# A change to a kernel

A Trainium2 kernel in raw Bass. Each change is traced through the code before it is run; then its result is given, and at the end why.

## The inputs

From the reference program:

~~~python
D_MODEL = 1024
BATCH = 1
SEQ = 256
DEPTH = 1
DEC_BATCH = 8
DEC_SEQ = 1
PAST_LEN = 2048
PAGE_SIZE = 128
SSD_HEADS = 16
SSD_HEADDIM = 64
SSD_D = SSD_HEADS * SSD_HEADDIM
SSD_GROUPS = 2
D_STATE = 128
CONV_W = 4
CONV_DIM = SSD_D + 2 * SSD_GROUPS * D_STATE
SSD_CHUNK = 64
HG_HEADS = 8
HG_DK = 128
HG_DV = 128
HG_D = HG_HEADS * HG_DV
HG_CHUNK = 32
D_MIX = SSD_D + HG_D
IN_SPLITS = (SSD_D, CONV_DIM, SSD_HEADS, HG_HEADS * HG_DK, HG_HEADS * HG_DK, HG_D, HG_D)
IN_COLS = sum(IN_SPLITS)
N_EGROUPS = 4
EXPERTS_PER_GROUP = 4
N_EXPERTS = N_EGROUPS * EXPERTS_PER_GROUP
EXPERT_FF = 512
TOP_K = 2
PLE_DIM = 256
EPS = 1e-6
kernel_name = 'hybrid_ssd_hgrn2_hmoe_decode_step'
~~~

The reference program's inputs, by name, type and shape:

~~~text
x_prompt: float32 [1, 256, 1024]
x_sample: float32 [8, 1, 1024]
state_ssm: float32 [1, 8, 16, 64, 128]
state_conv: float32 [1, 8, 3, 1536]
state_hgrn: float32 [1, 8, 8, 128, 128]
p_prompt: float32 [1, 1, 256, 256]
p_sample: float32 [1, 8, 1, 256]
norm_mix_w: float32 [1, 1024]
w_in: float32 [1, 1024, 6672]
conv_w: float32 [1, 4, 1536]
conv_b: float32 [1, 1536]
dt_bias: float32 [1, 16]
a_log: float32 [1, 16]
d_skip: float32 [1, 16]
ssd_norm_w: float32 [1, 1024]
lb_logits: float32 [2, 1024]
hg_norm_w: float32 [1, 1024]
w_out: float32 [1, 2048, 1024]
norm_ffn_w: float32 [1, 1024]
w_router_group: float32 [1, 1024, 4]
b_router_group: float32 [1, 4]
w_router_expert: float32 [1, 1024, 16]
b_router_expert: float32 [1, 4, 4]
w_exp_gate: float32 [1, 16, 1024, 512]
w_exp_up: float32 [1, 16, 1024, 512]
w_exp_down: float32 [1, 16, 512, 1024]
norm_ple_w: float32 [1, 1024]
w_ple_gate: float32 [1, 1024, 1024]
w_ple_proj: float32 [1, 256, 1024]
final_norm_w: float32 [1024]
~~~

## The kernel

This version passes the check below. Parts that the changes do not touch are left out, as marked.

~~~python
from contextlib import ExitStack
import concourse.bass as bass
import numpy as np
from concourse import mybir
ALU = mybir.AluOpType
ACT = mybir.ActivationFunctionType
AX = mybir.AxisListType
F32 = mybir.dt.float32
BF16 = mybir.dt.bfloat16
P = 128
D = 1024
NP_, NS = 256, 8
T = NP_ + NS
# ... lines 14 to 19 left out
HH, DK, DV = 8, 128, 128
# ... lines 21 to 32 left out
EPS = 1e-6
ARENA = 43400
TOK = [(0, 128), (128, 128), (256, 8)]
BIG = 1e30
C_Z, C_X, C_DT, C_Q = 0, SD, SD + CONV, SD + CONV + H
# ... lines 38 to 44 stand in the diff
LATE_ORDER = [k + 4 * half for k in range(4) for half in range(2)]
K_ID, K_CAUSAL, K_ONES, K_AFTER, K_LM, K_W4 = 0, 128, 256, 512, 640, 640 + 1024
K_IOTA = K_W4 + 4
K_TOK = K_IOTA + 384
K_EPS = K_TOK + 3
K_HALF = K_EPS + 1
K_N = K_HALF + 1
# ... lines 52 to 54 left out
def constants():
    i = np.arange(P)
    row, col = i[:, None], i[None, :]
    c = np.zeros((P, K_N), np.float32)
    c[:, K_ID:K_ID + P] = row == col
    c[:, K_CAUSAL:K_CAUSAL + P] = row <= col
# ... lines 61 to 70 stand in the diff
    c[:, K_EPS] = EPS
    c[:, K_HALF] = i >= CAP
    return np.concatenate([c, np.zeros((P, ZEROS), np.float32)], axis=1)
class JobList:
    def __init__(self):
        self.at = {}
    def add(self, *name):
        self.at[name] = len(self.at)
# ... lines 79 to 101 left out
def make_jobs():
# ... lines 103 to 120 left out
    for tt in range(2):
        for half in range(2):
# ... lines 123 to 131 left out
        a.add("st", i)
    for tt in range(2):
        for half in range(2):
            a.add("vtok", tt, half)
    for half in range(2):
# ... lines 137 to 144 stand in the diff
        if h == Y_NORM_AT:
            for g in range(G):
                a.add("yn", g)
        a.add("proj", P_Z + 2 * h)
        if h:
            for name in ("klt", "o", "sth"):
                a.add(name, h - 1)
        a.add("proj", P_Z + 2 * h + 1)
# ... lines 153 to 158 stand in the diff
        v.add("mix", c)
    a.add("norm", 1)
    v.add("rlog")
    v.add("rt")
    for tt in range(3):
        for half in range(2):
# ... lines 165 to 174 left out
    for tt in range(3):
        for half in range(2):
            (v if tt == 1 else a).add("out", tt, half)
    return a, v
def build(nc, ins, outs, consts):
    ja, jv = make_jobs()
# ... lines 181 to 183 left out
    bc_rows = dram("bc_rows", (NS, 2 * G * N))
    v_rows = dram("v_rows", (NS, HH * DV))
# ... lines 186 to 194 left out
    with ctx:
        def sb(name, shape):
            return ctx.enter_context(nc.sbuf_tensor(name, shape, F32))
        def sem(name):
            return ctx.enter_context(nc.semaphore(name))
        K = sb("K", [P, K_N])
        ident = K[:, K_ID:K_ID + P]
        ones = K[:, K_ONES:K_ONES + P]
        eps = K[:, K_EPS:K_EPS + 1]
# ... lines 204 to 210 left out
        def carve(*shape, at=None):
            if at is not None:
                used[0] = at
            n = int(np.prod(shape))
            v = arena[:, used[0]:used[0] + n]
            used[0] += n
            assert used[0] <= ARENA, used[0]
            if len(shape) == 1:
                return v
            names = "abcd"[:len(shape)]
            return v.rearrange(f"p ({' '.join(names)}) -> p {' '.join(names)}",
                               **{c: s for c, s in zip(names, shape)})
        PR = carve(NPROJ, T)
# ... lines 224 to 245 left out
        convu = carve(CT, NS, 3)
# ... lines 247 to 251 left out
        tail, bcs = rows_a[:, 0:CONV], rows_a[0:NS, CONV:CONV + 2 * G * N]
        EMq = [EM, rows_a[:, 0:4 * 384].rearrange("p (h l) -> p h l", h=4)]
        QK = [carve(2, 8, NP_, at=decode)]
        R = carve(2, NP_)
        L = carve(2, NP_)
# ... lines 257 to 265 stand in the diff
        stage_h = carve(HH, DV, at=early)
        vb = carve(2, HH * DV)
        assert used[0] <= early + CT * T
        vss = stage_h[0:NS, :, :].rearrange("p a b -> p (a b)")
        KK = sq
        ysq, osq, ms = PR[:, P_Z:P_Z + 8], PR[:, P_V:P_V + 8], PR[:, P_Q:P_Q + 8]
# ... lines 272 to 316 left out
        ple_in = ([K[:, K_AFTER + T * c:K_AFTER + T * (c + 1)] for c in range(4)] +
# ... lines 318 to 321 left out
        def small(*shape):
            n = int(np.prod(shape))
# ... lines 324 to 345 left out
        DX = small(NS, KT)
        EX = small(NS, KT)
        xds = small(NS, KT)
        yss = small(NS, KT)
# ... lines 350 to 365 left out
        dtx = sq[0:NS, 0:4, :].rearrange("p a b -> p (a b)")[:, 0:D]
        eax = sq[0:NS, 4:8, :].rearrange("p a b -> p (a b)")[:, 0:D]
        bank = [ctx.enter_context(nc.psum_tensor(f"bank{i}", [P, 512], F32)) for i in range(8)]
        a_full, a_took = sem("a_full"), sem("a_took")
        v_full, v_took = sem("v_full"), sem("v_took")
# ... lines 371 to 393 left out
        u1_ready, u1_used = sem("u1_ready"), sem("u1_used")
        store = sem("store")
        hg_sig, hg_fk = sem("hg_sig"), sem("hg_fk")
        drow_ready = sem("drow_ready")
# ... lines 398 to 404 stand in the diff
        u2_ready = sem("u2_ready")
        y_raw, gate_silu, sq_m, sd_m, mixed = (sem("y_raw"), sem("gate_silu"), sem("sq_m"), sem("sd_m"),
                                               sem("mixed"))
        r_in, r_exp = sem("r_in"), sem("r_exp")
# ... lines 409 to 424 left out
        def _(eng):
            eng.dma_start(K[:, :], consts[:, 0:K_N]).then_inc(ld_k, 16)
            for i, (t0, n) in enumerate(TOK):
# ... lines 428 to 432 left out
            for g, c in enumerate(starts):
# ... lines 434 to 437 left out
            def w_out_group(g):
                if g < 2:
                    eng.wait_ge(a_full, ja["proj", 4 * (11 + g) + 3] + 1)
                else:
                    eng.wait_ge(v_full, jv["mix", 2 * (g - 2) + 1] + 1)
# ... lines 443 to 446 left out
            def weights(m, t, ex, h, p, first):
                for k, (name, slot, full, used_by) in enumerate((
# ... lines 449 to 475 left out
            def ple_weights(done):
                eng.dma_start(ptok[:, 0:2], ins["p_prompt"][0, 0].rearrange("(t p) c -> p t c", p=P)).then_inc(done, 16)
                eng.dma_start(ptok[0:NS, 2], ins["p_sample"][0, :, 0]).then_inc(done, 16)
                eng.dma_start(wpp[:, :], w_pp).then_inc(done, 16)
            eng.wait_ge(v_full, jv["os", HH - 1] + 1)
            eng.wait_ge(a_took, ja["sth", HH - 1] + 1)
# ... lines 482 to 487 stand in the diff
            load_up(1)
            w_out_group(3)
            eng.wait_ge(mixed, KT + HH)
            load_down(1)
            eng.wait_ge(v_full, jv["mix", 5] + 1)
            load_up(2)
            eng.wait_ge(v_full, jv["mix", KT - 1] + 1)
# ... lines 495 to 499 left out
            def load_pairs():
# ... lines 501 to 503 left out
                for k in range(TOP_K):
                    r = pair_rows[k * T:(k + 1) * T]
                    eng.dma_start(pairs[:, 0:2, k], r[0:NP_].rearrange("(t p) d -> p t d", p=P)).then_inc(pair_in, 16)
                    eng.dma_start(pairs[0:NS, 2, k], r[NP_:T]).then_inc(pair_in, 16)
# ... lines 508 to 537 left out
            for tt, (t0, n) in enumerate(TOK):
                if tt == 1:
                    eng.wait_ge(v_took, jv["out", tt, 1] + 1)
# ... lines 541 to 546 left out
        def _(eng):
# ... lines 548 to 570 left out
            eng.wait_ge(v_took, jv["bcs"] + 1)
# ... lines 572 to 586 left out
            def s2_load(b):
                eng.dma_start(S2[:, b % 2], ins["state_hgrn"][0, b].rearrange("h k v -> k h v")).then_inc(s2_in[b % 2], 16)
            def s2_store(b):
                eng.wait_ge(s2_new, HH * (b + 1))
                eng.dma_start(outs[7][0, b].rearrange("h k v -> k h v"), S2[:, b % 2]).then_inc(s2_out[b % 2], 16)
            def vb_load(b):
                eng.dma_start(vb[:, b % 2], v_rows[b:b + 1].to_broadcast([P, HH * DV])).then_inc(vb_in[b % 2], 16)
# ... lines 594 to 608 left out
            for b in range(NS):
                s2_store(b)
                if b + 2 < NS:
                    vb_load(b + 2)
                    eng.wait_ge(v_full, jv["os", b] + 1)
# ... lines 614 to 624 left out
            eng.wait_ge(v_full, jv["mix", KT - 1] + 1)
# ... lines 626 to 676 left out
            eng.wait_ge(v_took, jv["idx"] + 1)
# ... lines 678 to 692 left out
        def _(eng):
            mm = nc.tensor.matmul
# ... lines 695 to 701 left out
            def open_v(*name):
                n = jv[name]
                if n >= 4:
                    eng.wait_ge(v_took, n - 3)
                return bank[4 + n % 4]
# ... lines 707 to 721 left out
            nc.tensor.transpose(open_v("prm")[:, 0:R_N], prow[0:R_N], ident[0:R_N, 0:R_N]).then_inc(v_full, 1)
# ... lines 723 to 740 left out
            nc.tensor.transpose(open_v("prmD")[:, 0:KT], drow[0:KT], ident[0:KT, 0:KT]).then_inc(v_full, 1)
# ... lines 742 to 745 left out
            last.then_inc(v_full, 1)
# ... lines 747 to 753 left out
            last.then_inc(v_full, 1)
# ... lines 755 to 759 left out
            last.then_inc(v_full, 1)
            for g in range(G):
                ps = open_v("cb", g)
                mm(ps[:, 0:NP_], CV[:, KT + g, 0:P], CV[:, KT + G + g, 0:NP_], start=True, stop=True)
                mm(ps[:, NP_:384], CV[:, KT + g, P:NP_], CV[:, KT + G + g, P:NP_], start=True, stop=True
                   ).then_inc(v_full, 1)
            eng.wait_ge(dtx_ready, 2)
            ps = open_v("dts")
            for k, src in enumerate((dtx, eax)):
                for f in range(KT):
                    c = (k * KT + f) * NS
                    last = nc.tensor.transpose(ps[:, c:c + NS], src[:, f * P:(f + 1) * P], ident[0:NS, 0:NS])
            last.then_inc(v_full, 1)
            ps = open_a("btok")
            for tt in range(2):
                for g in range(G):
                    last = nc.tensor.transpose(ps[:, (2 * tt + g) * P:(2 * tt + g + 1) * P],
                                               CV[:, KT + g, tt * P:(tt + 1) * P], ident)
# ... lines 778 to 780 left out
            after = K[:, K_AFTER:K_AFTER + P]
            mm(ps[:, 0:H], after, av[:, 0], start=True, stop=False)
            mm(ps[:, 0:H], ones, av[:, 1], start=False, stop=True)
            mm(ps[:, H:2 * H], after, av[:, 1], start=True, stop=True)
            mm(ps[:, 2 * H:3 * H], after, av[:, 0], start=True, stop=True).then_inc(a_full, 1)
            for i in range(3):
                ps = open_a("tail", i)
                for j in range(4):
                    last = nc.tensor.transpose(ps[0:11, j * P:(j + 1) * P], PR[:, 4 * i + j, NP_ - 3:T], ident)
                last.then_inc(a_full, 1)
            for tt in range(2):
                for half in range(2):
                    ps = open_v("xs", tt, half)
                    for j in range(4):
                        last = nc.tensor.transpose(ps[:, j * P:(j + 1) * P],
                                                   CV[:, 4 * half + j, tt * P:(tt + 1) * P], ident)
                    last.then_inc(v_full, 1)
# ... lines 798 to 804 left out
            def diff(q):
                heads = slice(4 * q, 4 * q + 4)
                eng.wait_ge(am_ready, 2)
                for part, (w, tile) in enumerate(((after, 0), (after, 1), (ones, 1))):
                    ps = open_a("diff", q, part)
                    mm(ps[:, :].rearrange("p (h l) -> p h l", h=4), w, AM[:, tile, heads], start=True, stop=True
                       ).then_inc(a_full, 1)
            def y_pair(f):
                ps = open_v("y", f)
                eng.wait_ge(m_ready, 2 * f + 2)
                pair = [(slice(HD * i, HD * i + HD), slice(HD * (2 * f + i), HD * (2 * f + i) + HD),
                         EMq[f // 2 % 2][:, (2 * f + i) % 4]) for i in range(2)]
                for r, c, m in pair:
                    mm(ps[r, 0:NP_], xdt[:, 0, c], m[:, 0:NP_], start=True, stop=False, skip_group_check=True)
                for r, c, m in pair:
                    last = mm(ps[r, P:NP_], xdt[:, 1, c], m[:, NP_:384], start=False, stop=True, skip_group_check=True)
                last.then_inc(v_full, 1)
# ... lines 822 to 827 left out
            for i in range(2):
                ps = open_a("st", i)
                for j in range(4):
                    f = 4 * i + j
                    for tt in range(2):
                        last = mm(ps[:, j * P:(j + 1) * P], xw[:, tt, f * P:(f + 1) * P],
                                  btok[:, tt, (f // 4) * N:(f // 4 + 1) * N], start=(tt == 0), stop=(tt == 1))
                last.then_inc(a_full, 1)
            for tt in range(2):
                for half in range(2):
                    ps = open_a("vtok", tt, half)
                    for j in range(4):
                        last = nc.tensor.transpose(ps[:, j * P:(j + 1) * P],
                                                   PR[:, P_V + 4 * half + j, tt * P:(tt + 1) * P], ident)
# ... lines 842 to 844 left out
            for half in range(2):
                ps = open_a("vs", half)
                for j in range(4):
                    last = nc.tensor.transpose(ps[0:NS, j * P:(j + 1) * P], PR[:, P_V + 4 * half + j, NP_:T], ident)
                last.then_inc(a_full, 1)
            def levels(h):
# ... lines 851 to 874 stand in the diff
                hc = slice(h * P, (h + 1) * P)
                ps = open_a("klt", h)
                eng.wait_ge(kl_ready, h // 2 + 1)
                for tt in range(2):
# ... lines 879 to 885 stand in the diff
                   ).then_inc(a_full, 1)
                ps = open_a("sth", h)
                eng.wait_ge(a_took, ja["klt", h] + 1)
                for tt in range(2):
                    last = mm(ps[:, 0:DV], klt[:, hl, tt], vtok[:, tt, hc], start=(tt == 0), stop=(tt == 1))
                last.then_inc(a_full, 1)
            for h in range(HH):
# ... lines 893 to 895 left out
                if h == Y_NORM_AT:
                    for g in range(G):
                        ps = open_a("yn", g)
                        eng.wait_ge(sq_m, 1)
                        for j in range(4):
                            last = mm(ps[:, 0:T], ones, ysq[:, 4 * g + j], start=(j == 0), stop=(j == 3))
# ... lines 902 to 913 left out
            def mix(c, ks):
                g = c // 2
                s = (13 + g) % 2
                if 0 in ks:
# ... lines 918 to 920 left out
                    ps = open_v("mix", c)
                ps = bank[4 + jv["mix", c] % 4]
                w = W[:, s].rearrange("p (k c) -> p k c", k=16)
                for k in ks:
                    if c == 0 and k >= KT:
                        eng.wait_ge(mixed, k + 1)
                    x = PR[:, k] if k < KT else PR[:, P_F + k - KT]
                    last = mm(ps[:, 0:T], w[:, k, (c % 2) * P:(c % 2) * P + P], x, start=(k == 0), stop=(k == 15))
# ... lines 929 to 934 stand in the diff
                eng.wait_ge(sq_m, 2 + h // 4)
                mm(ps[:, 0:T], ones, osq[:, h], start=True, stop=True).then_inc(a_full, 1)
            for c in range(2, 4):
                mix(c, range(KT))
            for c in range(4):
                mix(c, range(KT, 16))
            def router_part(k):
                ps = open_v("rlog") if k == 0 else bank[4 + jv["rlog"] % 4]
                eng.wait_ge(norm_done, KT + k + 1)
                last = mm(ps[0:20, 0:T], wr[:, k], hT[:, k], start=(k == 0), stop=(k == KT - 1))
                if k == KT - 1:
                    last.then_inc(v_full, 1)
            def turn_factors(ps, col):
                for i, (t0, n) in enumerate(TOK):
                    last = nc.tensor.transpose(ps[0:n, col + i:col + i + 1], rstd[0:1, 1, t0:t0 + n], ident[0:1, 0:1])
# ... lines 950 to 960 left out
            mm(ps[:, 0:T], ones, sq[:, 0], start=True, stop=True).then_inc(a_full, 1)
            def h_row(i, half):
                t0, n = TOK[i]
                ps = open_a("ht", i, half)
                for j in range(4):
                    last = nc.tensor.transpose(ps[0:n, j * P:(j + 1) * P], hT[:, 4 * half + j, t0:t0 + n], ident)
# ... lines 967 to 969 left out
            ps = open_v("rt")
            eng.wait_ge(v_took, jv["rlog"] + 1)
            for i, (t0, n) in enumerate(TOK):
                nc.tensor.transpose(ps[0:n, 20 * i:20 * i + 20], rstd[0:20, 0, t0:t0 + n], ident[0:20, 0:20])
            eng.wait_ge(a_took, ja["norm", 1] + 1)
            turn_factors(ps, 60).then_inc(v_full, 1)
# ... lines 976 to 978 left out
            def keep_busy(ps, times):
                for _ in range(times):
                    mm(ps[:, :], ident, K[:, 0:512], start=True, stop=True)
            eng.wait_ge(counting_ready, 1)
            eng.wait_ge(mt_ready, 2)
            ps = open_v("cnt")
            up_to, every = counting[:, 0:P], counting[:, P:2 * P]
            mm(ps[:, 0:4 * E], up_to, Mt[:, :, :], start=True, stop=False, skip_group_check=True)
            for i in range(3):
                last = mm(ps[:, E * (i + 1):4 * E].rearrange("p (t e) -> p t e", e=E), every,
                          Mt[:, i:i + 1].to_broadcast([P, 3 - i, E]), start=False, stop=(i == 2), skip_group_check=True)
            last.then_inc(v_full, 1)
            halves = [slice(CAP * c, CAP * c + CAP) for c in range(2)]
            ps = open_v("idx")
            eng.wait_ge(oh_ready, 1)
            for i in range(3):
                for c in range(3):
                    for r in halves:
                        last = mm(ps[r, 0:1], OH[:, 0, i], places[:, i, c:c + 1], start=(i == 0 and c == 0),
                                  stop=(i == 2 and c == 2))
            last.then_inc(v_full, 1)
            def table(name, first, turns):
                ps = open_v("tab", name)
                for t in range(first, turns):
                    eng.wait_ge(oh_ready, t + 1)
                    for i in range(3):
                        for r in halves:
                            last = mm(ps[r, RV * (t - first):RV * (t - first + 1)], OH[:, t, i], rv[:, i, t],
                                      start=(i == 0), stop=(i == 2))
                last.then_inc(v_full, 1)
            def over_table(ps):
                for t in range(2 * E):
                    eng.wait_ge(o_oh_ready, t + 1)
                    for i in range(3):
                        last = mm(ps[:, RV * t:RV * (t + 1)], o_OH[:, t % OH_SLOTS, i], rv[:, i, t % E], start=(i == 0), stop=(i == 2))
                    last.then_inc(o_oh_used if t < 2 * E - 1 else o_tab, 1)
            keep_busy(bank[4 + jv["tab", 0] % 4], 3)
            eng.wait_ge(rv_ready, 1)
            table(0, 0, TAB0)
            def gate(m, t, h, p, wait=True):
# ... lines 1019 to 1023 left out
                for k in range(KT):
                    last = mm(bank[p][:, :], o_xgT[:, p, k], wg[:, k], start=(k == 0), stop=(k == KT - 1))
# ... lines 1026 to 1114 left out
            def halves_act(t):
# ... lines 1116 to 1119 left out
                else:
                    eng.wait_ge(v_took, jv["tab", 1] + 1)
# ... lines 1122 to 1215 left out
            for c in range(KT):
# ... lines 1217 to 1222 left out
                last.then_inc(v_full, 1)
# ... lines 1224 to 1241 left out
            turn_factors(ps, 0).then_inc(v_full, 1)
            for half in range(2):
                out_row(open_v("out", 1, half), 1, half).then_inc(v_full, 1)
# ... lines 1245 to 1247 left out
        def _(eng):
            activation = nc.scalar.activation
            def full(*name):
                n = ja[name]
                eng.wait_ge(a_full, n + 1)
                return bank[n % 4]
# ... lines 1254 to 1277 left out
            def proj(n, func=ACT.Copy):
                activation(PR[:, n], full("proj", n)[:, 0:T], func).then_inc(a_took, 1)
# ... lines 1280 to 1293 left out
            activation(ea[0:NS], av[0:NS, 2], ACT.Exp).then_inc(ea_ready, 1)
            for n in range(P_Q, P_Q + 4):
# ... lines 1296 to 1301 left out
            def f_gates(h):
                ps = full("proj", P_F + h)[:, 0:T]
                activation(KK[:, h], ps, ACT.Sigmoid, scale=-1.0).then_inc(hg_sig, 1)
                activation(PR[:, P_F + h], ps, ACT.Sigmoid).then_inc(a_took, 1)
            eng.wait_ge(v_full, jv["dts"] + 1)
            for n in range(P_Q + 4, P_V + 4):
# ... lines 1308 to 1311 left out
                b = n - (P_Q + 5)
                if not 0 <= b < NS:
# ... lines 1314 to 1322 left out
            eng.wait_ge(s1_new, NS * KT)
# ... lines 1324 to 1326 left out
            for q in range(H // 4):
                if q == 1:
                    eng.wait_ge(tail_out, 32)
                if q >= 2:
                    eng.wait_ge(v_full, jv["y", 2 * (q - 2) + 1] + 1)
                em = EMq[q % 2]
                for part in range(3):
                    ps = full("diff", q, part)[:, :].rearrange("p (h l) -> p h l", h=4)
                    if part < 2:
                        activation(em[:, :, NP_ * part:NP_ * part + P], ps, ACT.Exp).then_inc(a_took, 1)
                    else:
                        for j in range(4):
                            last = activation(em[:, j, P:NP_], ps[:, j], ACT.Exp, bias=rest[:, 4 * q + j:4 * q + j + 1])
# ... lines 1340 to 1343 left out
            eng.wait_ge(v_full, jv["y", KT - 1] + 1)
# ... lines 1345 to 1349 left out
            eng.wait_ge(v_took, jv["y", KT - 1] + 1)
            for half in range(2):
                activation(vss[:, 512 * half:512 * half + 512], full("vs", half)[0:NS, :], ACT.Copy).then_inc(a_took, 1)
            def decode_kv(b):
                eng.wait_ge(vb_in[b % 2], 16 * (b // 2 + 1))
                for h in range(HH):
                    x = vb[:, b % 2, h * DV:(h + 1) * DV]
                    activation(x, x, ACT.Copy, scale=KK[:, h, NP_ + b:NP_ + b + 1]).then_inc(u2_ready, 1)
            def head_take(h):
                hl = h % 2
                if h == 0:
                    eng.wait_ge(st_out, 16)
                activation(klt[:, hl].rearrange("p a b -> p (a b)"), full("klt", h)[:, 0:NP_], ACT.Copy).then_inc(a_took, 1)
                activation(PR[:, P_F + h, 0:NP_], full("o", h)[:, 0:NP_], ACT.Copy).then_inc(a_took, 1)
                if h == 0:
                    eng.wait_ge(vs_out, 16)
                activation(stage_h[:, h], full("sth", h)[:, 0:DV], ACT.Copy).then_inc(a_took, 1)
            eng.wait_ge(hg_fk, 2 * HH)
            decode_kv(0)
            for h in range(HH):
                if h == Y_NORM_AT:
                    eng.wait_ge(y_raw, 1)
                    activation(ysq, PR[:, 0:KT], ACT.Square).then_inc(sq_m, 1)
# ... lines 1373 to 1377 left out
                proj(P_Z + 2 * h, ACT.Silu)
                if h:
                    head_take(h - 1)
                proj(P_Z + 2 * h + 1, ACT.Silu)
# ... lines 1382 to 1388 stand in the diff
            for h in range(HH):
                activation(ms[:, h], full("on", h)[:, 0:T], ACT.Ln, scale=1.0 / DV, bias=eps).then_inc(a_took, 1)
            eng.wait_ge(a_took, ja["on", HH - 1] + 1)
            for i in range(2):
                activation(ms[:, 4 * i:4 * i + 4], ms[:, 4 * i:4 * i + 4], ACT.Exp, scale=-0.5).then_inc(sd_m, 1)
            for c in range(KT):
                square(c, v_took, jv["mix", c] + 1)
# ... lines 1396 to 1445 left out
            for i, (t0, n) in enumerate(TOK):
# ... lines 1447 to 1472 left out
            for c in range(KT):
                eng.wait_ge(v_took, jv["pg", c] + 1)
# ... lines 1475 to 1481 left out
            eng.wait_ge(v_took, jv["sd"] + 1)
# ... lines 1483 to 1488 left out
        def _(eng):
# ... lines 1490 to 1494 left out
            def full(*name):
                n = jv[name]
                eng.wait_ge(v_full, n + 1)
                return bank[4 + n % 4]
            def took(*name):
                eng.wait_ge(v_took, jv[name] + 1)
            def tt(out, a, b, op=ALU.mult):
                return nc.vector.tensor_tensor(out, a, b, op)
# ... lines 1503 to 1508 left out
            def col(r):
# ... lines 1510 to 1513 left out
            def weighted(c, job, row):
                took(job, c)
                ts(hT[:, c], xT[:, c], col(row + c), ALU.mult).then_inc(norm_done, 1)
            def token_factors(k, ps):
                nc.vector.reciprocal(rtok[0:NS, k, 2:3], ps[0:NS, 2:3]).then_inc(rtok_ready, 1)
                return nc.vector.reciprocal(rtok[:, k, 0:2], ps[:, 0:2])
            def norm(k, row):
                eng.wait_ge(a_took, ja["norm", k] + 1)
                link(nc.vector.reciprocal(rstd[:, 0], rstd[:, 1]))
                for ft in range(KT):
                    stt(hT[:, ft], xT[:, ft], col(row + ft), rstd[:, 0], ALU.mult, ALU.mult).then_inc(norm_done, 1)
            nc.vector.tensor_copy(prm[:, 0:R_N], full("prm")[:, 0:R_N]).then_inc(v_took, 1)
# ... lines 1526 to 1534 left out
            nc.vector.tensor_copy(prm[:, R_N:R_N + KT], full("prmD")[:, 0:KT]).then_inc(v_took, 1)
            nc.vector.tensor_copy(convu.rearrange("p c b k -> p (c b k)"), full("cst")[:, 0:288]).then_inc(v_took, 1)
# ... lines 1537 to 1558 left out
            tt(dtr[0:NS, 2], ps[0:NS, 2 * H:3 * H], dtb[0:NS], ALU.add).then_inc(v_took, 1)
# ... lines 1560 to 1576 left out
            nc.vector.tensor_copy(dtx.rearrange("p (h q) -> p h q", q=HD), spread(dtv[0:NS, 2], HD)).then_inc(dtx_ready, 1)
            eng.wait_ge(ea_ready, 1)
            nc.vector.tensor_copy(eax.rearrange("p (h q) -> p h q", q=HD), spread(ea[0:NS], HD)).then_inc(dtx_ready, 1)
            causal = K[:, K_CAUSAL:K_CAUSAL + P].rearrange("p (o s) -> p o s", o=1).to_broadcast([P, H, P])
            nc.vector.tensor_copy(bcs, full("bcs")[0:NS, :]).then_inc(v_took, 1)
            for g in range(G):
                tt(CBm[:, g], full("cb", g)[:, 0:384], K[:, K_CAUSAL:K_CAUSAL + 384]).then_inc(v_took, 1)
            ps = full("dts")
            link(nc.vector.tensor_copy(DX, ps[:, 0:64].rearrange("p (f b) -> p b f", f=KT)))
            nc.vector.tensor_copy(EX, ps[:, 64:128].rearrange("p (f b) -> p b f", f=KT)).then_inc(v_took, 1)
            took("dts")
            tt(xds, CV[:, 0:KT, NP_:T].rearrange("p f b -> p b f"), DX).then_inc(xds_ready, 1)
            for i in range(2):
                for half in range(2):
                    tt(xdt[:, i, 512 * half:512 * half + 512].rearrange("p (h q) -> p h q", q=HD),
                       full("xs", i, half)[:, :].rearrange("p (h q) -> p h q", q=HD),
                       spread(dtv[:, i, 8 * half:8 * half + 8], HD)).then_inc(v_took, 1)
            for i in range(2):
                tt(AM[:, i], causal, spread(av[:, i], P)).then_inc(am_ready, 1)
            took("xs", 1, 1)
# ... lines 1597 to 1600 left out
            for b in range(NS):
# ... lines 1602 to 1613 left out
            eng.wait_ge(s1_new, NS * KT)
            link(tt(DX, CV[:, 0:KT, NP_:T].rearrange("p f b -> p b f"),
                    prm[:, R_N:R_N + KT].rearrange("p (o f) -> p o f", o=1).to_broadcast([P, NS, KT])))
            eng.wait_ge(a_took, ja["tail", 2] + 1)
            link(tt(PR[:, 0:KT, NP_:T].rearrange("p f b -> p b f"), yss, DX, ALU.add))
            def forget(h):
# ... lines 1620 to 1623 left out
                ts(KK[:, h], KK[:, h], oml[:, h:h + 1], ALU.mult).then_inc(hg_fk, 1)
                ts(PR[:, P_F + h], PR[:, P_F + h], oml[:, h:h + 1], ALU.mult, lb[:, h:h + 1], ALU.add).then_inc(hg_fk, 1)
# ... lines 1626 to 1628 left out
            def last_of(x, s):
                return x[:, :, :, s - 1:s].to_broadcast([P, 2, NP_ // (2 * s), s])
            def tree(pair, first=0, stop=8):
                h = slice(2 * pair, 2 * pair + 2)
                f2 = PR[:, P_F + 2 * pair:P_F + 2 * pair + 2, 0:NP_]
                q2 = PR[:, P_Q + 2 * pair:P_Q + 2 * pair + 2, 0:NP_]
                k2 = KK[:, h, 0:NP_]
                qk = QK[pair % 2]
                if pair >= 2 and first == 0:
                    eng.wait_ge(v_full, jv["off", 2 * pair - 3] + 1)
# ... lines 1639 to 1641 left out
                for a in range(first, stop):
# ... lines 1643 to 1647 left out
                    ol, orr = halves(qk[:, :, a], s)
# ... lines 1649 to 1670 left out
            def y_take(f):
                stt(PR[:, f, 0:NP_], CV[:, f, 0:NP_], col(R_N + f), full("y", f)[:, 0:NP_], ALU.mult, ALU.add
                    ).then_inc(v_took, 1)
# ... lines 1674 to 1676 left out
                tt(em, em, CBm[:, h // 8]).then_inc(m_ready, 1)
                if h % 2 and h >= 5:
                    y_take(h // 2 - 2)
            for f in range(KT - 2, KT):
                y_take(f)
# ... lines 1682 to 1711 stand in the diff
                    st = S2[:, h % 2, k]
                    stt(st, st, PR[:, P_F + k, NP_ + h:NP_ + h + 1], vb[:, h % 2, k * DV:(k + 1) * DV],
                        ALU.mult, ALU.add).then_inc(s2_new, 1)
                if h < HH - 2:
                    tree(h // 2 + 1, 4 * (h % 2), 4 * (h % 2) + 4)
                if h == Y_NORM_AT - 2:
                    eng.wait_ge(a_took, ja["proj", P_Z + KT - 1] + 1)
                    tt(y, y, PR[:, P_Z:P_Z + KT]).then_inc(y_raw, 1)
                if h == HH - 1:
                    eng.wait_ge(sd_m, 1)
# ... lines 1722 to 1728 stand in the diff
                    eng.wait_ge(a_took, ja["proj", P_G + KT - 1] + 1)
                last = stt(o[:, h], o[:, h], col(R_HN + h), PR[:, P_G + h], ALU.mult, ALU.mult)
            link(last)
            for h in range(HH):
# ... lines 1733 to 1738 left out
            nc.vector.tensor_copy(rv[:, :, :, 0], K[:, K_TOK:K_TOK + 1].rearrange("p (o c) -> p o c", o=1)
                                  .to_broadcast([P, 3, E]))
            for i, (t0, n) in enumerate(TOK):
# ... lines 1742 to 1744 left out
                ts(places[:, i, 0:1], K[:, K_TOK:K_TOK + 1], 2.0, ALU.mult)
            nc.vector.tensor_copy(counting, K[:, K_CAUSAL:K_CAUSAL + 2 * P]).then_inc(counting_ready, 1)
# ... lines 1747 to 1751 left out
            for c in range(KT):
                tt(xT[:, c], xT[:, c], full("mix", c)[:, 0:T], ALU.add).then_inc(v_took, 1)
# ... lines 1754 to 1761 left out
            def red(out, x, op):
                link(nc.vector.tensor_reduce(out, x, AX.X, op))
# ... lines 1764 to 1768 left out
            def top(out, x, op):
                return nc.vector.tensor_reduce(out, x, AX.X, op)
            def of_group(x):
                return x.rearrange("p t (g o) -> p t g o", o=1).to_broadcast([P, 3, EG, EPG])
            w4 = K[:, K_W4:K_W4 + 4].rearrange("p (o e) -> p o e", o=1).to_broadcast([P, 3, 4])
            link(nc.vector.memset(Mt[:, :, :], 0.0))
            nc.vector.tensor_copy(rstd[0:20, 0], full("rlog")[0:20, 0:T]).then_inc(v_took, 1)
# ... lines 1776 to 1779 left out
            ts(rt[0:NS, 2], ps[0:NS, 40:60], rtok[0:NS, 0, 2:3], ALU.mult).then_inc(v_took, 1)
            took("rt")
            w16 = K[:, K_W4:K_W4 + 4].rearrange("p (o g e) -> p o g e", o=1, g=1).to_broadcast([P, 3, EG, EPG])
# ... lines 1783 to 1806 left out
            tt(Mt[0:NS, 2].rearrange("p (g e) -> p g e", g=EG), first[0:NS, 2], second[0:NS, 2], ALU.add).then_inc(mt_ready, 1)
            def one_hots(start, stop):
                for t in range(start, stop):
                    tt(OH[:, t], K[:, K_IOTA:K_IOTA + CAP].rearrange("p (o s) -> p o s", o=1).to_broadcast([P, 3, CAP]),
# ... lines 1811 to 1815 left out
            nc.vector.tensor_reduce(most[:, :], ps[:, 3 * E:4 * E], AX.X, ALU.max).then_inc(v_took, 1)
            took("cnt")
            one_hots(1, TAB0)
            ts(first_at[:, :], full("idx")[:, 0:1], AWAY, ALU.add, K[:, K_HALF:K_HALF + 1], ALU.add).then_inc(v_took, 1)
# ... lines 1820 to 1870 left out
            tables(full("tab", 0), TAB0, 0).then_inc(v_took, 1)
# ... lines 1872 to 1921 left out
            def late_rows():
                at = late_at
                link(ts(at, tabf[:, SENT:E, 0], K[:, K_HALF:K_HALF + 1], ALU.subtract, 0.5, ALU.mult))
                ts(late_hot, K[:, K_IOTA:K_IOTA + T], -1.0, ALU.add, at[:, 0:1], ALU.is_equal).then_inc(late_ready, 1)
# ... lines 1926 to 1936 left out
            def weigh(n):
                eng.wait_ge(sum_took, 2 * KT + n + 1)
                ts(hT[:, n], xT[:, n], col(R_PLE + n), ALU.mult).then_inc(norm_done, 1)
            eng.wait_ge(tab_ready, 1)
            halves_mul(0)
            tables(full("tab", 1), E - TAB0, TAB0).then_inc(v_took, 1)
# ... lines 1943 to 1983 left out
            def gate_in(c):
                tt(gs[:, c % 2], full("pg", c)[:, 0:T], rstd[:, 0]).then_inc(v_took, 1)
            def add_ple(c):
# ... lines 1987 to 1990 left out
                ts(fT[:, c], xT[:, c], col(R_FIN + c), ALU.mult).then_inc(norm_done, 1)
# ... lines 1992 to 1996 left out
            token_factors(1, full("sd")).then_inc(v_took, 1)
            took("sd")
            for half in range(2):
                ts(ostage[:, 1, 512 * half:512 * half + 512], full("out", 1, half)[:, :], rtok[:, 1, 1:2], ALU.mult
                   ).then_inc(v_took, 1)
# ... lines 2002 to 2022 left out
~~~

## The check

Each version is built for the chip and then run in the instruction-level simulator with its race detector on. The run must end, and the outputs must be finite and agree with the reference within bounds. A version can fail by a data race, a semaphore race, a deadlock, NaN or inf, wrong values, a read of memory that it has not written, or a refusal by the build. The simulator fills memory that was never written with NaN and refuses most reads of bytes that still belong to an earlier tile. The race detector takes semaphore waits and drains, with what follows from them, as order. Queue order serves between TensorE's matmuls and transposes, except in the row-tile case below; on another engine it does not order a compute instruction's write after an earlier compute instruction's read, whatever the distance. It also counts as data races, when nothing orders them, two engines on one PSUM bank and 32-partition quadrant, reads included; two matmuls from different row tiles of one tiling mode into one bank and quadrant; and two Pool instructions in which different Q7 cores both read or both write the same 16 partitions, the cores being counted from each operand's start partition. A wait on an engine's compute instruction covers its earlier compute instructions. Most reads of SBUF or PSUM bytes last written under another tensor's name are refused, padding included.

## Change 1, to the kernel above

~~~diff
--- before.py
+++ after.py
@@ -38,7 +38,8 @@
 P_X, P_Q, P_F, P_V, P_Z, P_G = 0, 12, 20, 28, 36, 44
 NPROJ = 52
 Y_NORM_AT = 6
-LEVELS = 7
+BLK = P // 2
+NL = 7
 TAB0 = 4
 OH_SLOTS = 8
 RV = 8
@@ -61,10 +62,11 @@
     c[:, K_ONES:K_ONES + P] = 1.0
     c[:, K_ONES + P:K_ONES + 2 * P] = row <= col
     c[:, K_AFTER:K_AFTER + P] = row > col
-    for a in range(LEVELS):
-        x = row ^ col
-        c[:, K_LM + a * P:K_LM + (a + 1) * P] = (x >= 2 ** a) & (x < 2 ** (a + 1)) & (row < col)
-    c[:, K_LM + LEVELS * P:K_LM + (LEVELS + 1) * P] = row == col
+    r, q = row % BLK, np.arange(BLK)[None, :]
+    for a in range(NL - 1):
+        x = r ^ q
+        c[:, K_LM + a * BLK:K_LM + (a + 1) * BLK] = (x >= 2 ** a) & (x < 2 ** (a + 1)) & (r < q)
+    c[:, K_LM + (NL - 1) * BLK:K_LM + NL * BLK] = r == q
     c[:, K_W4:K_W4 + 4] = [4, 3, 2, 1]
     c[:, K_IOTA:K_IOTA + 3 * P] = np.arange(1, 3 * P + 1)
     c[:, K_TOK:K_TOK + 3] = row + P * np.arange(3)
@@ -137,8 +139,7 @@
         a.add("vs", half)
     for h in range(HH):
         for tt in range(2):
-            for b in range(2):
-                v.add("lv", h, tt, b)
+            v.add("lv", h, tt)
         v.add("off", h)
         if h:
             v.add("os", h - 1)
@@ -153,6 +154,7 @@
     for name in ("klt", "o", "sth"):
         a.add(name, HH - 1)
     v.add("os", HH - 1)
+    v.add("ot")
     for h in range(HH):
         a.add("on", h)
     for c in range(KT):
@@ -257,9 +259,11 @@
         S2 = carve(2, HH, DV, at=decode + 5120)
         assert used[0] <= ARENA
         QK.append(carve(2, 8, NP_, at=temp))
-        LVt = carve(2, 8, P)
+        LVt = carve(2, NL, BLK)
         AT = carve(2, 384)
         klt = carve(2, 2, P)
+        Qz = carve(HH, NS, NS)
+        orow = carve(2 * DV)
         assert used[0] <= decode
         KL = [carve(2, NP_, at=KT * T), carve(2, NP_)]
         assert used[0] <= P_Q * T
@@ -398,7 +402,8 @@
         mixers_done = sem("mixers_done")
         lb_exp, lb_in = sem("lb_exp"), sem("lb_in")
         qk_ready, kl_ready = sem("qk_ready"), sem("kl_ready")
-        at_ready = sem("at_ready")
+        lv_masked, at_sum, at_moved = sem("lv_masked"), sem("at_sum"), sem("at_moved")
+        qz_ready = sem("qz_ready")
         vs_out, vb_in = sem("vs_out"), [sem("vb_in0"), sem("vb_in1")]
         s2_in = [sem("s2_in0"), sem("s2_in1")]
         s2_new, s2_out = sem("s2_new"), [sem("s2_out0"), sem("s2_out1")]
@@ -482,6 +487,7 @@
             eng.wait_ge(mixers_done, 1)
             load_gate(0)
             load_up(0)
+            eng.wait_ge(v_full, jv["ot"] + 1)
             load_down(0)
             w_out_group(2)
             load_gate(1)
@@ -851,24 +857,32 @@
                 qk, hl = QK[h // 2 % 2], h % 2
                 eng.wait_ge(qk_ready, 16 * (h // 2 + 1))
                 for tt in range(2):
-                    tk = slice(tt * P, (tt + 1) * P)
-                    for b in range(2):
-                        ps = open_v("lv", h, tt, b)
-                        for j in range(4):
-                            a = 4 * b + j
-                            if a < LEVELS:
-                                x = y = qk[:, hl, a, tk]
-                            else:
-                                x, y = KK[:, h, tk], PR[:, P_Q + h, tk]
-                            last = mm(ps[:, j * P:(j + 1) * P], x, y, start=True, stop=True)
-                        last.then_inc(v_full, 1)
+                    ps = open_v("lv", h, tt)
+                    blocks = [slice(tt * P + BLK * i, tt * P + BLK * i + BLK) for i in range(2)]
+                    for a in range(NL):
+                        for i, tk in enumerate(blocks):
+                            x = qk[:, hl, a, tk] if a < NL - 1 else KK[:, h, tk]
+                            y = qk[:, hl, a, tk] if a < NL - 1 else PR[:, P_Q + h, tk]
+                            mm(ps[BLK * i:BLK * i + BLK, BLK * a:BLK * a + BLK], x, y, start=True, stop=True)
+                    mm(ps[0:BLK, BLK * NL:BLK * NL + BLK], qk[:, hl, NL - 1, blocks[0]], qk[:, hl, NL - 1, blocks[1]],
+                       start=True, stop=True).then_inc(v_full, 1)
                 ps = open_v("off", h)
                 mm(ps[:, 0:P], qk[:, hl, 7, 0:P], qk[:, hl, 7, P:NP_], start=True, stop=True).then_inc(v_full, 1)
             def decode_out(b):
                 ps = open_v("os", b)
-                for h in range(HH):
-                    eng.wait_ge(s2_new, HH * b + h + 1)
-                    last = mm(ps[:, h:h + 1], S2[:, b % 2, h], PR[:, P_Q + h, NP_ + b:NP_ + b + 1], start=True, stop=True)
+                eng.wait_ge(qz_ready, 2)
+                for half in range(2):
+                    eng.wait_ge(s2_new, HH * b + 4 * half + 4)
+                    for i in range(4):
+                        h = 4 * half + i
+                        last = mm(ps[32 * i:32 * i + NS, DV * half:DV * half + DV], Qz[:, h, b], S2[:, b % 2, h],
+                                  start=True, stop=True)
+                last.then_inc(v_full, 1)
+            def decode_turn():
+                ps = open_v("ot")
+                eng.wait_ge(v_took, jv["os", HH - 1] + 1)
+                for half in range(2):
+                    last = nc.tensor.transpose(ps[:, DV * half:DV * half + DV], orow[:, DV * half:DV * half + DV], ident)
                 last.then_inc(v_full, 1)
             def head_out(h):
                 hl = h % 2
@@ -879,7 +893,6 @@
                     last = nc.tensor.transpose(ps[:, tt * P:(tt + 1) * P], KL[h // 2 % 2][:, hl, tt * P:(tt + 1) * P], ident)
                 last.then_inc(a_full, 1)
                 ps = open_a("o", h)
-                eng.wait_ge(at_ready, 2 * (h + 1))
                 eng.wait_ge(v_took, jv["off", h] + 1)
                 mm(ps[:, 0:NP_], vtok[:, 0, hc], AT[:, hl, 0:NP_], start=True, stop=False, skip_group_check=True)
                 mm(ps[:, P:NP_], vtok[:, 1, hc], AT[:, hl, NP_:384], start=False, stop=True, skip_group_check=True
@@ -929,6 +942,8 @@
                 if 15 in ks:
                     last.then_inc(v_full, 1)
             for c in range(2):
+                if c:
+                    decode_turn()
                 mix(c, range(KT))
             for h in range(HH):
                 ps = open_a("on", h)
@@ -1382,7 +1397,7 @@
                 if h < HH - 1:
                     decode_kv(h + 1)
             head_take(HH - 1)
-            eng.wait_ge(v_took, jv["os", HH - 1] + 1)
+            eng.wait_ge(v_took, jv["ot"] + 1)
             eng.wait_ge(a_took, ja["sth", HH - 1] + 1)
             for i in range(2):
                 activation(osq[:, 4 * i:4 * i + 4], PR[:, P_F + 4 * i:P_F + 4 * i + 4], ACT.Square).then_inc(sq_m, 1)
@@ -1682,30 +1697,53 @@
             eng.wait_ge(a_full, ja["st", 1] + 1)
             eng.wait_ge(st_out, 16)
             eng.wait_ge(hg_fk, 2 * HH)
-            def mask(h, i, b):
-                r = 2 * h + i - 1
-                if b == 0 and r > 0:
-                    eng.wait_ge(at_ready, r)
-                tt(LVt[:, i, 4 * b:4 * b + 4].rearrange("p a b -> p (a b)"), full("lv", h, i, b)[:, :],
-                   K[:, K_LM + 512 * b:K_LM + 512 * b + 512]).then_inc(v_took, 1)
+            nc.vector.memset(AT[BLK:P, :, 0:BLK], 0.0)
+            nc.vector.memset(AT[BLK:P, :, NP_:NP_ + BLK], 0.0)
+            nc.vector.memset(Qz[:, :, :, :], 0.0).then_inc(qz_ready, 1)
+            eng.wait_ge(qz_ready, 1)
+            nc.vector.tensor_copy(Qz.rearrange("p h b c -> p h (b c)")[:, :, 0:NS * NS:NS + 1], PR[:, P_Q:P_Q + HH, NP_:T]
+                                  ).then_inc(qz_ready, 1)
+            def mask(h, i):
+                if h:
+                    eng.wait_ge(at_sum, 2 * h + i - 1)
+                tt(LVt[:, i].rearrange("p a b -> p (a b)"), full("lv", h, i)[:, 0:NL * BLK], K[:, K_LM:K_LM + NL * BLK]
+                   ).then_inc(lv_masked, 1)
+            def own_block(h, i):
+                return AT[:, h % 2, NP_ * i:NP_ * i + P]
             def level_sum(h, i):
-                took("lv", h, i, 1)
-                nc.vector.tensor_reduce(AT[:, h % 2, 256 * i:256 * i + P], LVt[:, i].rearrange("p a c -> p c a"),
-                                        AX.X, ALU.add).then_inc(at_ready, 1)
+                eng.wait_ge(lv_masked, 2 * h + i + 1)
+                nc.vector.tensor_reduce(own_block(h, i)[:, BLK:P], LVt[:, i].rearrange("p a c -> p c a"), AX.X, ALU.add
+                                        ).then_inc(at_sum, 1)
+            def first_block(h, i):
+                eng.wait_ge(at_sum, 2 * h + i + 1)
+                nc.vector.tensor_copy(own_block(h, i)[0:BLK, 0:BLK], own_block(h, i)[0:BLK, BLK:P]).then_inc(at_moved, 1)
+            def between(h, i):
+                eng.wait_ge(at_moved, 2 * h + i + 1)
+                nc.vector.tensor_copy(own_block(h, i)[0:BLK, BLK:P], full("lv", h, i)[0:BLK, NL * BLK:NL * BLK + BLK]
+                                      ).then_inc(v_took, 1)
+            def take_decoded(b):
+                ps = full("os", b)[:, 0:2 * DV]
+                if b:
+                    took("os", b - 1)
+                    tt(orow, orow, ps, ALU.add).then_inc(v_took, 1)
+                else:
+                    nc.vector.tensor_copy(orow, ps).then_inc(v_took, 1)
             y = PR[:, 0:KT]
             o = PR[:, P_F:P_F + HH]
             for h in range(HH):
-                mask(h, 0, 0)
-                mask(h, 0, 1)
-                mask(h, 1, 0)
+                for i in range(2):
+                    mask(h, i)
                 if h >= 2:
                     eng.wait_ge(a_full, ja["o", h - 2] + 1)
-                level_sum(h, 0)
-                mask(h, 1, 1)
+                for i in range(2):
+                    level_sum(h, i)
+                for i in range(2):
+                    first_block(h, i)
+                for i in range(2):
+                    between(h, i)
                 nc.vector.tensor_copy(AT[:, h % 2, P:2 * P], full("off", h)[:, 0:P]).then_inc(v_took, 1)
-                level_sum(h, 1)
                 if h:
-                    nc.vector.tensor_copy(o[:, :, NP_ + h - 1], full("os", h - 1)[:, 0:HH]).then_inc(v_took, 1)
+                    take_decoded(h - 1)
                 eng.wait_ge(s2_in[h % 2], 16 * (h // 2 + 1))
                 for k in range(HH):
                     eng.wait_ge(u2_ready, h * HH + k + 1)
@@ -1722,7 +1760,10 @@
                     eng.wait_ge(y_raw, 1)
                     for f in range(KT):
                         stt(y[:, f], y[:, f], col(R_SN + f), rstd[:, f // 4], ALU.mult, ALU.mult).then_inc(mixed, 1)
-            nc.vector.tensor_copy(o[:, :, T - 1], full("os", HH - 1)[:, 0:HH]).then_inc(v_took, 1)
+            take_decoded(HH - 1)
+            nc.vector.tensor_copy(o[:, :, NP_:T].rearrange("p (a i) b -> p a i b", a=2),
+                                  full("ot")[:, 0:2 * DV].rearrange("p (a i r) -> p a i r", a=2, i=4)[:, :, :, 0:NS]
+                                  ).then_inc(v_took, 1)
             for h in range(HH):
                 if h % 4 == 0:
                     eng.wait_ge(sq_m, 2 + h // 4)
~~~

### Trace

1. The diff, hunk by hunk.
- Constants: `LEVELS` gives way to `BLK` = 64 and `NL` = 7. The masks fill 448 columns from `K_LM`.
- Jobs: one "lv" job per (h, tt), and a new v job "ot" after ("os", 7). Bank numbers `4 + n % 4` shift.
- Carves: `LVt` becomes (2, 7, 64). `Qz` (8, 8, 8) and `orow` (256) are new.
- Semaphores: `at_ready` goes. `lv_masked`, `at_sum`, `at_moved` and `qz_ready` come.
- DMA queue: a wait on `jv["ot"] + 1` before `load_down(0)`.
- `levels`: 64×64 matmuls. `decode_out`: `Qz` stationary, 8 output partitions at 32i. `decode_turn`: transposes `orow`.
- `head_out` loses its `at_ready` wait.
- `decode_turn()` is called between `mix(0)` and `mix(1)`.
- ScalarE waits on "ot" before its squares.
- VectorE: memsets, the `Qz` diagonal, `mask`, `level_sum`, `first_block`, `between`, `take_decoded`, and a final copy from "ot".

2. Space. `LVt` falls from 2·8·128 = 2048 to 2·7·64 = 896 columns. `Qz` and `orow` add 512 + 256 = 768. The region shrinks by 384, so `assert used[0] <= decode` still holds.

3. Matmuls of "lv". Level a writes `ps[64i:64i+64, 64a:64a+64]` for a = 0..6 and i = 0, 1. That covers columns 0:448 on all 128 partitions, exactly what `mask` reads. The last matmul writes `ps[0:64, 448:512]`, exactly what `between` reads. Each has `start=True, stop=True`, so cleared bits harm nothing. All contract over 128 partitions, so no two row tiles meet.

4. Values in `AT`. Levels 0..5 pair tokens with xor below 64, slot 6 is the diagonal, and the old level 6 (row < 64 ≤ col) is the last matmul. The mask uses `row % BLK`, so both partition halves get the same pattern. `level_sum` writes columns 64:128 on all partitions. Rows 64:128 there are block (1,1), already in place. `first_block` moves rows 0:64 to columns 0:64, a disjoint range. `between` then fills rows 0:64, columns 64:128. Rows 64:128 of columns 0:64 and 256:320 are memset to zero once and never rewritten. All 384 columns are written before TensorE reads.

5. Semaphore counts on VectorE. For h = 0 `lv_masked`, `at_sum` and `at_moved` each run 1, 2, and the waits 2h+i+1 are 1, 2. For h = 1, `mask(1, 0)` waits `at_sum` ≥ 1, which is `level_sum(0, 0)`, the earlier reader of `LVt[:, 0]`. For h = 7, i = 1, it waits 14, which is `level_sum(6, 1)`. `level_sum(h)` overwrites `AT[:, h % 2]` after `a_full` ≥ `ja["o", h - 2] + 1`; that matmul waited on ("off", h−2) being taken, which covers the older VectorE accesses.

6. Does `head_out` lose cover with `at_ready` gone? It keeps `wait_ge(v_took, jv["off", h] + 1)`. The "off" copy now follows both `level_sum`, `first_block` and `between` calls on VectorE, and a wait on an engine's compute instruction covers its earlier compute instructions, the two memsets included. `v_took` still rises once per job in list order: lv0, lv1, off, os. Bank reuse is therefore covered.

7. What does "os" write into its bank? `mm(ps[32 * i:32 * i + NS, DV * half:DV * half + DV], Qz[:, h, b], S2[:, b % 2, h])` has a [128, 8] stationary operand. It writes partitions 0:8, 32:40, 64:72 and 96:104, columns 0:256. The Trainium skill, "PSUM — Partial Sum Buffer", states that bytes a matmul does not write keep their old data and stay readable. `take_decoded` reads `full("os", b)[:, 0:2 * DV]`, all 128 partitions, so 96 partitions come from earlier jobs.

8. Are those partitions unwritten memory? The bank is the same tensor, `bank4` to `bank7`. The four consecutive "xs" jobs wrote `ps[:, j * P:(j + 1) * P]` for j = 0..3, so every v bank was filled completely. The read is of written bytes. Let n0 = `jv["lv", 0, 0]`. The jobs run lv00 = n0, lv01 = n0+1, off0 = n0+2, lv10 = n0+3, lv11 = n0+4, off1 = n0+5, os0 = n0+6. From h = 1 each trip has four jobs, so os0..os6 sit at n0+6+4b, all in the bank of off0. Its columns 0:128 hold off0, and 128:256 hold an earlier result. ("os", 7) is n0+31, the bank of off7, last filled by lv01 and the "off" jobs. All are finite results that the kernel also consumes, so sums of eight stay finite.

9. Does the leftover reach an output? The transposes in `decode_turn` put `orow` partition p into column 128·half + p. The final copy takes `"p (a i r)"` with r in 0:8, columns 128a + 32i + r, the written partitions only. The leftover lands in unread columns. Partition 32i + c receives q·S only for b = c, since `Qz[:, h, b, c]` is nonzero on the diagonal alone (stride 9, eight elements, 0 to 63). Head 4a + i matches `h = 4 * half + i`. The values agree.

10. Order on `Qz` and `orow`. The memset raises `qz_ready` to 1, the copy waits for 1 and raises it to 2, and TensorE waits for 2. `take_decoded(b)` waits `took("os", b - 1)` before its in-place add, which has one PSUM input. `decode_turn` waits for ("os", 7) taken. These bytes lie in the `temp` region beside `AT`, written after `a_full` ≥ ("st", 1) and `st_out`. The earlier owners of the region are left out. `Qz` starts 3968 columns after `QK[1]`'s end was... corrected: `Qz` starts at offset 896 + 768 + 512 = 2176 past `QK[1]`, and `orow` ends at 2944, inside the old extent of 3328 that the same waits preceded.

11. Slots and deadlock at the end. ("os", 7) = m, "ot" = m+1, mix0..3 = m+2..m+5. TensorE opens mix0 first (`v_took` ≥ m−1), then "ot" (≥ m−2, then m+1), mix1 (≥ m), mix2 (≥ m+1), mix3 (≥ m+2, "ot" taken, same bank as "ot"). `mix(0, range(KT))` raises no `v_full`, so "ot" keeps its count. VectorE reaches `take_decoded(7)` after raising `mixed`, without needing "ot". "on" waits `sq_m`, which follows "ot" taken; `decode_turn` precedes it on TensorE. No cycle forms.

12. The final copy writes `o[:, :, NP_:T]`, the forget gates that the state updates read. ("os", 7) waited `s2_new` ≥ 64, and `take_decoded(7)` waited on it, so the write follows those reads. ScalarE squares wait for "ot" taken. `load_down(0)` waits for the last TensorE read of `orow`; its destination is left out.

13. Legality. Output starts 0, 32, 64, 96 are the positions the Trainium skill, "TensorE: Matmul & The Clock Gate", allows. Each matmul is its own group. All operands are fp32, and VectorE starts are 0 or 64.

14. Weighing. No printed line shows a fault. The riskiest access is the 128-partition read in `take_decoded`, closed by the full-bank "xs" writes and the `0:NS` selection. The remaining risk sits in unseen owners of `temp` and unseen DMA destinations. A pass is the forecast.

Verdict before the run: it passes the check (chance of passing: 72 in 100).

### Result

The version passed the check. It also gave the right result on a Trainium2 chip.

## Why change 1 passed

A near version failed with a data race:

~~~text
PsumBankConflict: PSUM bank conflict (core 0): PE WRITE(bank4) and the earlier PE WRITE(bank4) both use PSUM bank 4, partitions 0-31, and nothing orders them: the earlier instruction is PE instruction #1007 and engine PE is only synchronized with PE instructions through #998. PSUM collision: two Tensor Engine matmuls from different row tiles (stationary operands at SBUF partitions 0 and 32, tiling mode 32x128) write the same PSUM bank quadrant (partitions 0-127 and 0-127) without ordering. The PE array runs different row tiles of one tiling mode concurrently; on trn2 this is NRT error 1004 (PSUM_COLLISION) at 4 or more fp32 columns per matmul and silently wrong sums at 1-2 columns.
[cut]
~~~

From that version to this one:

~~~diff
--- before.py
+++ after.py
@@ -882,8 +882,6 @@
                 ps = open_v("ot")
                 eng.wait_ge(v_took, jv["os", HH - 1] + 1)
-                for h in range(HH):
-                    r = slice(32 * (h % 4), 32 * (h % 4) + NS)
-                    last = nc.tensor.transpose(ps[:, NS * h:NS * h + NS], orow[r, DV * (h // 4):DV * (h // 4) + DV],
-                                               ident[r, r])
+                for half in range(2):
+                    last = nc.tensor.transpose(ps[:, DV * half:DV * half + DV], orow[:, DV * half:DV * half + DV], ident)
                 last.then_inc(v_full, 1)
             def head_out(h):
@@ -1764,5 +1762,6 @@
                         stt(y[:, f], y[:, f], col(R_SN + f), rstd[:, f // 4], ALU.mult, ALU.mult).then_inc(mixed, 1)
             take_decoded(HH - 1)
-            nc.vector.tensor_copy(o[:, :, NP_:T], full("ot")[:, 0:HH * NS].rearrange("p (h b) -> p h b", h=HH)
+            nc.vector.tensor_copy(o[:, :, NP_:T].rearrange("p (a i) b -> p a i b", a=2),
+                                  full("ot")[:, 0:2 * DV].rearrange("p (a i r) -> p a i r", a=2, i=4)[:, :, :, 0:NS]
                                   ).then_inc(v_took, 1)
             for h in range(HH):
~~~

The riskiest place was the way from `orow` back to `o`. `decode_out` leaves results on partitions 0:8, 32:40, 64:72 and 96:104. `decode_turn` transposes whole blocks, `orow[:, DV * half:DV * half + DV]` with the full `ident`, so both operands start at partition 0 and span 128. Only one row tile writes the "ot" bank, and queue order serves.

The near version transposed `orow[r, ...]` with `ident[r, r]`, r starting at `32 * (h % 4)`. Its eight transposes came from four row tiles, and all wrote one bank on all partitions, `ps[:, NS * h:NS * h + NS]`, with no wait between them. The message names stationary operands at SBUF partitions 0 and 32 in tiling mode 32x128 on bank4, likely h = 0 and h = 1. Disjoint columns do not help. The rule comes from the message; the Trainium skill, "PSUM — Partial Sum Buffer", agrees that different row tiles may not access one bank at once and that software must order them. No run of the near version on a chip is shown.

The whole-block form carries 96 leftover partitions along. The "xs" jobs wrote those bank bytes earlier, and `[:, :, :, 0:NS]` keeps columns 128a + 32i + r, r below 8, so no leftover reaches `o`.

The trace in hindsight. Steps 8 and 9 decided it: the leftover partitions are written, finite bytes and `0:NS` drops them. Row tiles were checked only for "lv" (step 3), not for the `decode_turn` transposes, where the near version failed. Step 8 is false where it puts ("os", 7) in the bank of off7, last filled by lv01 and the "off" jobs. lv01 sits at n0+1 and off1 to off7 at n0+5 to n0+29 in steps of four, while n0+31 falls in the bank of n0+3, which took lv10 to lv70. So ("os", 7) sits in the bank of lv70, whose columns 0:256 the level matmuls wrote on all 128 partitions, and the step's conclusion stands. Step 10's first figure, 3968, is wrong; its corrected offsets 2176 and 2944 hold. Steps 10 and 12 rested on left-out lines; the pass settles `temp` and `load_down(0)`.

To carry over. When transposes or matmuls take operand slices that start at different 32-partition offsets, check whether they write the same PSUM bank and quadrant with only queue order between them. When a whole 128-partition block is moved instead, check who wrote the unused partitions and which columns the later copy selects.
